# A change to a kernel

A Trainium2 kernel in raw Bass. Each change is traced through the code before it is run; then its result is given, and at the end why.

## The inputs

From the reference program:

~~~python
D_MODEL = 1024
BATCH = 1
SEQ = 256
DEPTH = 2
GRID_W = 64
CTX_LEN = 256
HEAD_DIM = 64
FOURIER_GROUPS = 4
FOURIER_GROUP_CH = 64
FOURIER_W = FOURIER_GROUPS * FOURIER_GROUP_CH
G_HEADS = 8
G_KV = 2
G_GROUP = G_HEADS // G_KV
W_HEADS = 4
W_KV = 2
W_GROUP = W_HEADS // W_KV
WINDOW = 128
Q_BLOCK = 128
N_BRANCH = 3
SPLIT_SIZES = (FOURIER_W,
               G_HEADS * HEAD_DIM, G_KV * HEAD_DIM, G_KV * HEAD_DIM,
               W_HEADS * HEAD_DIM, W_KV * HEAD_DIM, W_KV * HEAD_DIM,
               N_BRANCH * D_MODEL)
IN_W = sum(SPLIT_SIZES)
ROPE_THETA = 10000.0
N_EXPERTS = 16
CAPACITY_FACTOR = 2
EXPERT_FF = D_MODEL
EPS = 1e-6
NEG_INF = -1e30
DEPTH_2 = 1
CHUNK = 64
GLA_HEADS = 4
GLA_DK = 64
GLA_DV = 128
GLA_INNER = GLA_HEADS * GLA_DV
GLA_RANK = 16
GLA_GATE_NORM = 16.0
SSD_HEADS = 8
SSD_P = 64
SSD_N = 64
SSD_GROUPS = 2
SSD_INNER = SSD_HEADS * SSD_P
SSD_CONV_DIM = SSD_INNER + 2 * SSD_GROUPS * SSD_N
CONV_K = 3
D_MIX = GLA_INNER + SSD_INNER
def setup_inputs(seed=0):
    out = dict(first_inputs(seed))
    for name, value in second_inputs(seed + 1).items():
        if name != "x":
            out[name + "_2"] = value
    return out
def setup_inputs(seed=0):
    import zlib
    import numpy as np
    out = dict(_drawn_inputs(seed))
    spreads = {}
    factors = {'b_ada': 3.889,
     'norm1_g': 3.868,
     'q_norm_g': 8.0,
     'k_norm_g': 8.0,
     'sink': 8.0,
     'norm2_g': 2.735,
     'conv_b_2': 5.67,
     'gla_bg_f_2': 4.813,
     'gla_bg_b_2': 4.282,
     'd_skip_2': 4.48}
    for name, (base, spread) in spreads.items():
        noise = np.random.default_rng([zlib.crc32(name.encode()), seed]).standard_normal(out[name].shape)
        drawn = base * np.exp(spread * noise) if base else spread * noise
        out[name] = __import__('jax').numpy.asarray(drawn.astype(out[name].dtype))
    for name, factor in factors.items():
        out[name] = (out[name] * factor).astype(out[name].dtype)
    return out
~~~

## The kernel

This version passes the check below. Parts that the changes do not touch are left out, as marked.

~~~python
from contextlib import ExitStack
import numpy as np
import concourse.bass as bass
from concourse import mybir
F32 = mybir.dt.float32
ACT = mybir.ActivationFunctionType
ALU = mybir.AluOpType
AX = mybir.AxisListType.X
P = 128
D = 1024
KD = D // P
KH = KD // 2
# ... lines 13 to 29 left out
def constants():
# ... lines 31 to 64 left out
    for l in range(1, 8):
        half = 1 << (l - 1)
        lev.append(((j >> l) == (i >> l)) & (((j // half) & 1) != ((i // half) & 1)))
    put("levels", np.stack(lev, 1))
    return np.concatenate(parts, 1).astype(np.float32)
def mod_steps():
    early = [((0, 0), None), (None, (0, 0)), ((0, 1), None), (None, (0, 1))]
    first = {0: ((0, 2), None), 1: ((0, 3), None), 2: ((0, 4), (0, 3)), 3: ((0, 5), (0, 4)), 5: ((1, 0), None), 6: ((1, 1), (1, 0)),
             7: ((1, 2), (1, 1)), 8: ((1, 3), None), 9: ((1, 4), (1, 3)), 10: ((1, 5), None), 11: (None, (1, 4))}
    second = {0: ((2, 0), None), 1: ((2, 1), (2, 0)), 2: ((2, 2), (2, 1)), 3: ((2, 3), None), 4: ((2, 4), (2, 3)), 5: ((2, 5), (2, 4))}
    return early, {0: first, 1: second}
# ... lines 76 to 78 left out
    def step(self, name, k=1):
# ... lines 80 to 87 left out
        before = self.holder.get(r)
# ... lines 89 to 97 left out
def build(nc: bass.Bass, A, out):
    with ExitStack() as ctx:
# ... lines 100 to 108 left out
        S = Sems()
# ... lines 110 to 117 left out
        silu_pad = sb("silu_c", 78)
        silu_c = silu_pad[:, 0:48].rearrange("p (l k s) -> p l k s", l=3, k=KD)
# ... lines 120 to 126 left out
        banks = [ctx.enter_context(nc.psum_tensor(f"bank{i}", [P, 512], F32)) for i in range(2 * POOL)]
# ... lines 128 to 149 left out
        hT = area(0, KD, 512)
# ... lines 151 to 227 left out
        def big(w, c0, c1):
            return w[:, c0:c1].rearrange("(k p) n -> p k n", p=P)
# ... lines 230 to 237 left out
        EARLY_STEPS, LATE_STEPS = mod_steps()
# ... lines 239 to 277 left out
        BC = area(18944, 2, 512)
        XW = hT[:, :, SEQ:512]
        SS = hT[:, 0:2, SEQ:512]
        W = area(21504, 3, 512)
        intra = area(15872, 2, 512)
        prod2 = area(13824, 512)
        O = X[:, 2:4, :]
        oT2 = area(0, KD, SEQ)
        Y = area(4096, 2, D)
        gate3_b = area(8192, 2, D)
        y_junk = area(22528, 512)
        xn3 = area(10240, 2, D)
        h3T = area(12288, KD, SEQ)
        ffT = area(14336, FB, SEQ)
        ff_silu = area(19968, 2, SEQ)
        rows2 = sb("gla_ssd_gains", 648)
        gla_gain, ssd_gain, skip_gain = rows2[:, 0:128], rows2[:, 128:640], rows2[:, 640:648]
        wg = vec_in.rearrange("p (d h) n -> p d (h n)", d=2)
        dt_bias, neg_a = small[0:16, 100:101], small[0:16, 101:102]
        def load_block2(sp, load, load_cols, T, load_mod_step):
            due = T.step
            w = A["w_in_2"][0]
            load_cols(w, B_X, B_X + 512)
            load((lambda r: slot_view(r)[:, :, 0:272], big(w, B_X + 512, B_END)),
                 (lambda r: slot_view(r)[:, :, 272:304], big(w, B_LR, B_Z)))
            for c0 in (B_Q, B_V, B_R, B_Z):
                load_cols(w, c0, c0 + 512)
            for n in range(2):
                load_cols(A["w_out_2"][0], 512 * n, 512 * n + 512)
            for c0 in range(0, D_FF, 512):
                for name in ("w_gate_2", "w_up_2"):
                    load_cols(A[name][0], c0, min(c0 + 512, D_FF))
            for n in range(2):
                for k0 in range(0, FB, KD):
                    k1 = min(k0 + KD, FB)
                    src = A["w_down_2"][0][k0 * P:k1 * P, n * 512:n * 512 + 512].rearrange("(k p) n -> p k n", p=P)
                    load((lambda r, kk=k1 - k0: slot_view(r)[:, 0:kk, :], src))
        def pe_block2(pe, T, next_slot, release, turn, turn_streams, turn_half, bank, dense, broadcast_gate):
# ... lines 316 to 327 stand in the diff
                for par in range(2):
                    rows_ = slice(64 * par, 64 * par + 64)
                    pe.wait_ge(S("freeD"), due("freeD"))
                    b = bank_of("D", T.n["freeD"])
                    for t in range(2):
                        for blk in range(2):
                            at = (2 * t + blk) * P
                            i = 1 - t if cross else t
                            mm = pe.matmul(b[:, at:at + P], keys[rows_, blk, t * P:t * P + P], queries[rows_, blk, i * P:i * P + P],
                                           start=True, stop=True)
                    mm.then_inc(S("fullD"), 1)
# ... lines 339 to 345 stand in the diff
            for blk in range(2):
                rows_of("DA"[blk % 2], r, blk * P, P, 512)
            rows_of("D", r, 256, 16, 512)
            rows_of("D", r, 272, 32, 512)
            release("D")
            r = next_slot()
            pe.wait_ge(S(f"slot_landed{r}"), due(f"slot_landed{r}", 16))
            for blk in range(4):
                rows_of("D" if blk < 2 else "A", r, blk * P, P, SEQ if blk < 2 else 512)
            release("A")
            pe.wait_ge(S("lr_ready"), due("lr_ready"))
            pe.wait_ge(S("wg_landed"), due("wg_landed", 32))
            for d in range(2):
                for blk in range(2):
                    pe.wait_ge(S("freeD"), due("freeD"))
                    b = bank_of("D", T.n["freeD"])
                    pe.matmul(b[:, :], wg[0:32, d, blk * P:blk * P + P], lr_rows[0:32, :], start=True, stop=True)\
                        .then_inc(S("fullD"), 1)
            r = next_slot()
            pe.wait_ge(S(f"slot_landed{r}"), due(f"slot_landed{r}", 16))
            for t in range(2, TILES):
                dense("DA"[t % 2], t, r, hT)
            def own_tokens():
                held = r
                for name in "vrz":
                    if name != "v":
                        held = next_slot()
                        pe.wait_ge(S(f"slot_landed{held}"), due(f"slot_landed{held}", 16))
                    for t in range(2):
                        pe.wait_ge(S("freeA"), due("freeA"))
                        b = bank_of("A", T.n["freeA"])
                        for k in range(KD):
                            mm = pe.matmul(b[:, :], hT[:, k, t * P:t * P + P], slot_view(held)[:, k, :],
                                           start=(k == 0), stop=(k == KD - 1))
                            if k == KH - 1 and name != "z":
                                yield
                        mm.then_inc(S("fullA"), 1)
                        if t:
# ... lines 384 to 481 left out
                    for par in range(2):
                        h = 2 * blk + par
                        pe.matmul(b[:, h * P:h * P + P], att[:, par, (2 * t + blk) * P:(2 * t + blk + 1) * P],
                                  V2[:, t, h * P:h * P + P], start=False, stop=False)
                        mm = pe.matmul(b[:, h * P:h * P + P], att8[:, par, (2 * (1 - t) + blk) * P:(2 * (1 - t) + blk + 1) * P],
                                       V2[:, 1 - t, h * P:h * P + P], start=False, stop=(par == 1))
                mm.then_inc(S("fullD"), 1)
            for h in range(8):
                if h < 6:
                    row_out(h + 2)
                pe.wait_ge(S("w_ready"), due("w_ready"))
                pe.wait_ge(S("freeA"), due("freeA"))
                b = bank_of("A", T.n["freeA"])
                for t in range(2):
                    for j in range(2):
                        mm = pe.matmul(b[:, t * HD:t * HD + HD], W[:, h % 3, j * SEQ + t * P:j * SEQ + t * P + P],
                                       XS[:, j, h * HD:h * HD + HD], start=(j == 0), stop=(j == 1))
                mm.then_inc(S("fullA"), 1)
                if h in (1, 2):
                    next(own)
            pe.wait_ge(S("post_rows_ready"), 1)
            for g in range(2):
                for n in range(2):
                    q = 64 * g + 32 * n
                    b = bank("A")
                    pe.matmul(b[:, :], ident[q:q + 2, q:q + 1].to_broadcast([2, P]), gate_rows[q:q + 2, 2, :],
                              start=True, stop=True).then_inc(S("fullA"), 1)
            pe.wait_ge(S("o_ready"), due("o_ready"))
            turn_streams(O, range(2))
            pe.wait_ge(S("oT2_ready_dve"), due("oT2_ready_dve", 4))
            pe.wait_ge(S("oT2_ready_act"), due("oT2_ready_act", 4))
            halves = [next_slot(), next_slot()]
            for r in halves:
                pe.wait_ge(S(f"slot_landed{r}"), due(f"slot_landed{r}", 16))
            for t in range(2):
                for r in halves:
                    dense("D", t, r, oT2)
                    y_jobs.append(T.n["freeD"])
# ... lines 520 to 527 stand in the diff
                ru = next_slot()
                pe.wait_ge(S(f"slot_landed{ru}"), due(f"slot_landed{ru}", 16))
                for blk in range(min(4, (D_FF - c0) // P)):
                    pe.wait_ge(S("freeD"), due("freeD"))
# ... lines 532 to 537 stand in the diff
                    if c0 == 0 and blk == 0:
                        ff_first.append(T.n["freeD"])
                release("D", 2)
            pe.wait_ge(S("ffT_ready"), due("ffT_ready", FB))
            for n in range(2):
                pe.wait_ge(S("freeD"), due("freeD"))
                b0 = bank_of("D", T.n["freeD"])
                pe.wait_ge(S("freeD"), due("freeD"))
                b1 = bank_of("D", T.n["freeD"])
                bs = (b0, b1)
                y_jobs.extend((T.n["freeD"] - 1, T.n["freeD"]))
                for k0 in range(0, FB, KD):
                    r = next_slot()
                    pe.wait_ge(S(f"slot_landed{r}"), due(f"slot_landed{r}", 16))
                    for t in range(2):
                        for k in range(k0, min(k0 + KD, FB)):
                            mm = pe.matmul(bs[t][:, :], ffT[:, k, t * P:t * P + P], slot_view(r)[:, k - k0, :],
                                           start=(k == 0), stop=(k == FB - 1))
                            if k == FB - 1:
                                mm.then_inc(S("fullD"), 1)
                    pieces = 1
                    if k0 + KD >= FB:
                        release("D", 3)
        ff_first = []
        y_jobs = []
        def dve_block2(dve, T, modulate_stream):
            due = T.step
            def bc(v, n):
                return v.unsqueeze(2).to_broadcast([P, v.shape[1], n])
            modulate_stream(4, 0, hT)
            for t in range(2):
                dve.tensor_scalar(X[:, t, :], xg_rows[:, t, :], fin[:, 12 + 2 * t:13 + 2 * t], None, ALU.mult).then_inc(S("x1_ready"), 1)
                dve.wait_ge(S("x1_ready"), due("x1_ready"))
            def take_x(blk):
                dve.wait_ge(S("fullD"), due("fullD"))
                b = bank_of("D", T.n["fullD"])
                dve.tensor_copy(x_raw[:, blk, :], b[:, :]).then_inc(S("freeD"), 1)
                dve.wait_ge(S("freeD"), due("freeD"))
# ... lines 576 to 704 left out
            def level_args(l):
                half = 1 << (l - 1)
                v = lev[:, l % 2, :].rearrange("p (w b n two h) -> p w b n two h", w=2, b=2, two=2, h=half)
                def c(d, off):
                    return Cg[:, d, :, 0, off:off + 256].rearrange("p b (n two h) -> p b n two h", two=2, h=half)
                f1, f0, b0 = c(0, 1), c(0, 0), c(1, 0)
                mf = f0[:, :, :, 1, 0:1].to_broadcast([P, 2, 128 // half, half])
                mb = b0[:, :, :, 1, 0:1].to_broadcast([P, 2, 128 // half, half])
# ... lines 713 to 774 left out
                dve.tensor_tensor(bc_g[:, 0:4:3, :], tiles_[:, 0:4:3, :], C("after").unsqueeze(1).to_broadcast([P, 2, P]), ALU.mult).then_inc(S("dve_step"), 1)
# ... lines 776 to 909 left out
                dve.tensor_scalar(iv[:, t:t + 1], c, 1.0 / D, iv[:, t:t + 1] if n else EPS, ALU.mult, ALU.add).then_inc(S("dve_step"), 1)
                dve.wait_ge(S("dve_step"), due("dve_step"))
                if n:
                    dve.reciprocal(iv[:, t:t + 1], iv[:, t:t + 1]).then_inc(S("inv_ready"), 1)
                    dve.wait_ge(S("inv_ready"), due("inv_ready"))
                dve.tensor_tensor(Y[:, t, n * 512:n * 512 + 512], b[:, :], gate3_b[:, g, n * 512:n * 512 + 512], ALU.mult).then_inc(S("freeD"), 1)
                dve.wait_ge(S("freeD"), due("freeD"))
            def add_y(t, signal):
                dve.wait_ge(S("rstd_ready"), due("rstd_ready"))
                for n in range(2):
                    half = slice(n * 512, n * 512 + 512)
                    dve.scalar_tensor_tensor(out=X[:, t, half], in0=Y[:, t, half], scalar=rs[:, t:t + 1], in1=X[:, t, half],
                                             op0=ALU.mult, op1=ALU.add).then_inc(S(signal), 1)
                    dve.wait_ge(S(signal), due(signal))
            dve.wait_ge(S("gate3_ready"), due("gate3_ready"))
            for t in range(2):
                take_y(t, 0, 0)
                take_y(t, 1, 0)
                add_y(t, "x2_ready")
                for n in range(2):
                    dve.wait_ge(S("squares_ready"), due("squares_ready"))
                    dve.tensor_scalar(inv[:, t:t + 1], ss[:, 2 * t + n:2 * t + n + 1], 1.0 / D, inv[:, t:t + 1] if n else EPS,
                                      ALU.mult, ALU.add).then_inc(S("dve_step"), 1)
                    dve.wait_ge(S("dve_step"), due("dve_step"))
                dve.reciprocal(inv[:, t:t + 1], inv[:, t:t + 1]).then_inc(S("inv_ready"), 1)
                dve.wait_ge(S("inv_ready"), due("inv_ready"))
                dve.wait_ge(S("rstd_ready"), due("rstd_ready"))
                dve.tensor_scalar(xn3[:, t, :], X[:, t, :], rstd[:, t:t + 1], None, ALU.mult).then_inc(S("xn_ready"), 1)
                dve.wait_ge(S("xn_ready"), due("xn_ready"))
            modulate_stream(5, 0, h3T)
            for blk in range(FB):
                dve.wait_ge(S("fullD"), due("fullD"))
                b = bank_of("D", T.n["fullD"])
                dve.wait_ge(S("ff_silu_ready"), due("ff_silu_ready"))
                dve.tensor_tensor(ffT[:, blk, :], b[:, SEQ:512], ff_silu[:, blk % 2, :], ALU.mult).then_inc(S("ffT_ready"), 1)
                dve.wait_ge(S("ffT_ready"), due("ffT_ready"))
                dve.memset(flag, 0.0).then_inc(S("freeD"), 1)
                dve.wait_ge(S("freeD"), due("freeD"))
# ... lines 948 to 955 stand in the diff
            modulate_stream(4, 0, hT)
            act.wait_ge(S("x1_ready"), due("x1_ready", 2))
            for blk in (1, 3, 5):
                act.wait_ge(S("fullA"), due("fullA"))
                b = bank_of("A", T.n["fullA"])
                act.activation(x_raw[:, blk, :], b[:, :], ACT.Copy).then_inc(S("freeA"), 1)
                act.wait_ge(S("freeA"), due("freeA"))
                act.activation(flag_a, zero, ACT.Copy).then_inc(S("x_raw_ready_act"), 1)
                act.wait_ge(S("x_raw_ready_act"), due("x_raw_ready_act"))
            def log1p_exp_neg_abs(dst, src):
                act.activation(dst, src, ACT.Abs).then_inc(S("act_step"), 1)
                act.wait_ge(S("act_step"), due("act_step"))
                act.activation(dst, dst, ACT.Exp, scale=-1.0).then_inc(S("act_step"), 1)
                act.wait_ge(S("act_step"), due("act_step"))
                act.activation(dst, dst, ACT.Ln, bias=ones[0:dst.shape[0], :]).then_inc(S("act_step"), 1)
                act.wait_ge(S("act_step"), due("act_step"))
            act.wait_ge(S("dt_raw_ready"), due("dt_raw_ready"))
            act.wait_ge(S("block2_rows_landed"), 16 * N_ROWS2)
            log1p_exp_neg_abs(dt_rows[0:16, :], dt_raw[0:16, :])
            act.activation(neg_a, neg_a, ACT.Exp).then_inc(S("act_step"), 1)
            act.wait_ge(S("act_step"), due("act_step"))
            act.activation(flag_a, zero, ACT.Copy).then_inc(S("dt_log_ready"), 1)
            act.wait_ge(S("dt_log_ready"), due("dt_log_ready"))
            for blk in range(2):
                act.wait_ge(S("fullA"), due("fullA"))
                b = bank_of("A", T.n["fullA"])
                act.activation(kc[:, blk, :], b[:, :], ACT.Copy).then_inc(S("freeA"), 1)
                act.wait_ge(S("freeA"), due("freeA"))
            act.wait_ge(S("gates_raw_ready"), due("gates_raw_ready"))
            log1p_exp_neg_abs(gate_tmp, gates)
            act.activation(flag_a, zero, ACT.Copy).then_inc(S("gates_log_ready"), 1)
            act.wait_ge(S("gates_log_ready"), due("gates_log_ready"))
            act.wait_ge(S("conv_ready"), due("conv_ready", 6))
            for blk in range(6):
                act.activation(xbc[:, blk, :], xbc[:, blk, :], ACT.Silu, bias=vecs[:, 2, 80 + blk:81 + blk]).then_inc(S("act_step"), 1)
                act.wait_ge(S("act_step"), due("act_step"))
            act.activation(flag_a, zero, ACT.Copy).then_inc(S("xbc_ready"), 1)
# ... lines 993 to 1135 left out
            for t in range(2):
                for n in range(2):
                    act.wait_ge(S("out_ready_rows"), 2 * t + n + 1)
# ... lines 1139 to 1147 left out
        def _(pe):
# ... lines 1149 to 1163 left out
            def mod_step(cur, turned):
                if cur:
                    l, seg = cur
                    pe.wait_ge(S("freeD"), due("freeD"))
                    b = bank_of("D", T.n["freeD"])
                    r0 = next_slot()
                    pe.wait_ge(S(f"slot_landed{r0}"), due(f"slot_landed{r0}", 16))
                    r1 = next_slot()
                    pe.wait_ge(S(f"slot_landed{r1}"), due(f"slot_landed{r1}", 16))
                    for k in range(KH):
                        for half, r in ((0, r0), (1, r1)):
                            for n in range(2):
                                at = 64 * half + 32 * n
                                col = 2 * (KD * l + KH * half + k)
                                mm = pe.matmul(b[at:at + 32, :], silu_pad[:, col:col + 32], wide(r)[:, k, n * 512:n * 512 + 512],
                                               start=(k == 0), stop=(k == KH - 1))
                    mm.then_inc(S("fullD"), 1)
                    release("D", 2)
                if turned:
                    pe.wait_ge(S("seg_row_ready"), due("seg_row_ready"))
                    pe.wait_ge(S("freeD"), due("freeD"))
                    b = bank_of("D", T.n["freeD"])
                    for k in range(KD):
                        for n in range(2):
                            base = 64 * (turned[1] % 3)
                            q, pair = slice(base, base + 34), slice(base + 32 * n, base + 32 * n + 2)
                            if turned[0] < DEPTH and turned[1] > 2:
                                mm = pe.matmul(b[64 * n:64 * n + 64, 2 * k:2 * k + 2], row_tmp[q, k:512:KD], ident[q, pair], start=True, stop=True)
                            elif k // KH == n:
                                at = (k % KH) * P
                                mm = pe.matmul(b[:, 2 * k:2 * k + 2], row_tmp[q, at:at + P], ident[q, pair], start=True, stop=True)
                    mm.then_inc(S("fullD"), 1)
            def turn_streams(src, tiles, strided=False):
                for k in range(KD):
                    pool = "DA"[k % 2]
                    pe.wait_ge(S("free" + pool), due("free" + pool))
                    b = bank_of(pool, T.n["free" + pool])
                    for t in tiles:
                        mm = turn(b[:, t * P:t * P + P], src[:, t, every8(k) if strided else slice(k * P, k * P + P)])
                        if t == tiles[-1]:
                            mm.then_inc(S("full" + pool), 1)
            def dense(pool, t, r, lhs, c0=0, c1=512, ks=KD, signal=None):
                pe.wait_ge(S("free" + pool), due("free" + pool))
                b = bank_of(pool, T.n["free" + pool])
                for k in range(ks):
                    mm = pe.matmul(b[:, 0:c1 - c0], lhs[:, k, t * P:t * P + P], slot_view(r)[:, k, c0:c1],
                                   start=(k == 0), stop=(k == ks - 1))
                mm.then_inc(S("full" + pool), 1)
                return mm
            def broadcast_gate(l, g, streams):
                for s in range(streams):
                    for n in range(2):
                        q = 64 * g + 32 * n
                        rows_ = slice(q, q + 2)
                        pe.wait_ge(S("freeD"), due("freeD"))
                        b = bank_of("D", T.n["freeD"])
                        pe.matmul(b[:, :], ident[rows_, q + s:q + s + 1].to_broadcast([2, P]), gate_rows[rows_, l, :],
                                  start=True, stop=True).then_inc(S("fullD"), 1)
            def turn_half(src, s, pool, odd):
                if odd:
                    pe.wait_ge(S("xn_ready"), due("xn_ready", 2))
                for i in range(2):
                    b = bank(pool)
                    for j in range(2):
                        for t in range(2):
                            at, k = (2 * j + t) * P, 4 * i + 2 * j + odd
                            mm = turn(b[:, at:at + P], src[:, 2 * s + t, k * P:k * P + P])
                    mm.then_inc(S("full" + pool), 1)
# ... lines 1232 to 1237 stand in the diff
                weights = [next_slot(), next_slot(), next_slot()]
                def in_proj(u, t):
                    lone = t not in own
                    dense("DA"[t % 2], t, weights[u], hT, 256 if lone else 0, 512)
# ... lines 1242 to 1250 stand in the diff
                for t in own[1:]:
                    if t == 2:
                        wait_stream()
                    in_proj(0, t)
                release("A")
                if l:
                    wait_stream()
                for u in (1, 2):
                    pe.wait_ge(S(f"slot_landed{weights[u]}"), due(f"slot_landed{weights[u]}", 16))
                    for t in tiles:
                        in_proj(u, t)
                    release("A")
                if l == 0:
                    pe.wait_ge(S("const_landed"), 16)
                pe.wait_ge(S("fourier_in_dve"), due("fourier_in_dve"))
                pe.wait_ge(S("fourier_in_act"), due("fourier_in_act"))
                for s in range(len(own) // 2):
                    for c in range(2):
                        pe.wait_ge(S("freeD"), due("freeD"))
                        b = bank_of("D", T.n["freeD"])
                        for t in range(2):
                            mm = pe.matmul(b[:, :], Z[:, 2 * s + t, c * P:c * P + P], C("dft_pos", 2, 512)[:, t, :],
                                           start=(t == 0), stop=(t == 1))
                        mm.then_inc(S("fullD"), 1)
                    for c in range(2):
                        pe.wait_ge(S("four_ready"), due("four_ready"))
                        pe.wait_ge(S("freeA"), due("freeA"))
                        b = bank_of("A", T.n["freeA"])
                        pe.matmul(b[:, 0:SEQ], C("dft_cos"), four[:, c, 0:SEQ], start=True, stop=False)
                        pe.matmul(b[:, 0:SEQ], C("dft_nsin"), four[:, c, SEQ:512], start=False, stop=True)\
                            .then_inc(S("fullA"), 1)
                pe.wait_ge(S("z_ready_act"), due("z_ready_act"))
                pe.wait_ge(S("rope_ready"), due("rope_ready"))
                for t in tiles:
                    turn_k(t)
                for t in own:
                    turn_q(t, "DA"[t // 2])
                heads_out = attention(l, len(own) // 2)
                for n in range(2):
                    for br, ks in ((0, 2), (1, 4), (2, 2)):
                        rg = next_slot()
                        pe.wait_ge(S(f"slot_landed{rg}"), due(f"slot_landed{rg}", 16))
                        for t in own:
                            dense("A", t, rg, hT)
# ... lines 1295 to 1317 left out
                if l == 0:
                    dense("D", 2, r0, mT)
                    turn_tokens(0)
                    route, b = bank("D"), bank("D")
                    dense_half(b, 2, r1, mT, 0)
                    logits(l, 0, route)
                    dense_half(b, 2, r1, mT, 1)
                    turn_logits(0)
                    route, b = bank("D"), bank("D")
                    dense_half(b, 3, r0, mT, 0)
                    turn_aff(0, route)
                    dense_half(b, 3, r0, mT, 1)
                    route, b = bank("D"), bank("D")
                    dense_half(b, 3, r1, mT, 0)
                    turn_places(0, route)
                    dense_half(b, 3, r1, mT, 1)
                release("D", 2)
            def bank(pool):
                pe.wait_ge(S("free" + pool), due("free" + pool))
                return bank_of(pool, T.n["free" + pool])
            def dense_half(b, t, r, lhs, half):
                for k in range(KH * half, KH * half + KH):
                    mm = pe.matmul(b[:, :], lhs[:, k, t * P:t * P + P], slot_view(r)[:, k, :], start=(k == 0), stop=(k == KD - 1))
                if half:
                    mm.then_inc(S("fullD"), 1)
            def turn_tokens(s):
                pe.wait_ge(S("xn_ready"), due("xn_ready", 2))
                for i in range(4):
                    pool = "DA"[i % 2]
                    b = bank(pool)
# ... lines 1348 to 1352 left out
            def logits(l, s, b):
# ... lines 1354 to 1356 left out
                pe.wait_ge(S("hT_ready_dve"), due("hT_ready_dve", 2))
                pe.wait_ge(S("hT_ready_act"), due("hT_ready_act", 2))
# ... lines 1359 to 1363 left out
            def turn_logits(s):
                pe.wait_ge(S("logit_parts_ready"), due("logit_parts_ready"))
                b = bank("D")
# ... lines 1367 to 1379 left out
            def gather(s, ks, pools):
                for k in ks:
                    pool = pools[k % len(pools)]
                    b = bank(pool)
# ... lines 1384 to 1386 left out
            def turn_picks(s, pool):
                pe.wait_ge(S("pick_g_ready"), due("pick_g_ready"))
                for t in (2 * s, 2 * s + 1):
                    b = bank(pool)
# ... lines 1391 to 1393 left out
            def broadcast_gate2(l, streams):
                for s in range(streams):
                    for n in range(2):
                        q = 64 + 32 * n
                        b = bank("A")
                        pe.matmul(b[:, :], ident[q:q + 2, q + s:q + s + 1].to_broadcast([2, P]), gate_rows[q:q + 2, l, :],
                                  start=True, stop=True).then_inc(S("fullA"), 1)
            def turn_q(t, pool):
                for c0, pairs in ((GQ, 4), (WQ, 2)):
                    pe.wait_ge(S("free" + pool), due("free" + pool))
                    b = bank_of(pool, T.n["free" + pool])
                    for j in range(pairs):
                        mm = turn(b[:, j * P:j * P + P], Z[:, t, c0 + j * P:c0 + j * P + P])
# ... lines 1407 to 1412 left out
            def attention(l, streams):
# ... lines 1414 to 1426 left out
                for step, (s, t, grp) in enumerate(groups):
# ... lines 1428 to 1454 left out
                    if step in LATE_STEPS[l]:
                        mod_step(*LATE_STEPS[l][step])
                return T.n["freeA"]
            def experts(l):
# ... lines 1459 to 1468 left out
                logits(l, last, bank("D"))
# ... lines 1470 to 1474 left out
                turn_aff(last, bank("D"))
# ... lines 1476 to 1479 left out
                turn_places(last, bank("D"))
                pe.wait_ge(S("pick_ready"), due("pick_ready"))
                gather(last, range(KD), "DA")
# ... lines 1483 to 1490 left out
                def gate_up(e, half, banks_):
# ... lines 1492 to 1495 left out
                    for k in range(KH):
                        for n in range(2):
                            for c, r in ((0, rg), (64, ru)):
                                mm = pe.matmul(banks_[n][c:c + R, :], xgT[:, KH * half + k, e, 0:R], wide(r)[:, k, n * 512:n * 512 + 512],
                                               start=(half == 0 and k == 0), stop=(half == 1 and k == KH - 1))
                            if half == 1 and k == KH - 1:
                                mm.then_inc(S("fullD"), 1)
                    if half == 0:
# ... lines 1504 to 1512 left out
                def down(e):
# ... lines 1514 to 1516 left out
                    for half in range(2):
                        r = next_slot()
                        pe.wait_ge(S(f"slot_landed{r}"), due(f"slot_landed{r}", 16))
                        for k in range(KH):
                            for n in range(2):
                                mm = pe.matmul(b[64 * n:64 * n + R, :], hidT[:, KH * half + k, 0:R], wide(r)[:, k, n * 512:n * 512 + 512],
                                               start=(half == 0 and k == 0), stop=(half == 1 and k == KH - 1))
                        if half == 0:
# ... lines 1525 to 1527 left out
                def broadcast_final_gain():
                    pe.wait_ge(S("final_gain_landed"), 2 * 16)
                    for q in (0, 32):
                        b = bank("A")
# ... lines 1532 to 1539 left out
                if l == 0:
                    pe.wait_ge(S("freeA"), POOL + put_copied)
                pair = (next_bank(), next_bank())
                gate_up_jobs[l, 0] = T.n["freeD"] - 1
                gate_up(0, 0, pair)
                gate_up(0, 1, pair)
                for e in range(E):
                    turned = next_bank()
                    if e + 1 < E:
                        pair = (next_bank(), next_bank())
                        gate_up_jobs[l, e + 1] = T.n["freeD"] - 1
                        gate_up(e + 1, 0, pair)
                    turn_hidden(e, turned)
                    if e + 1 < E:
                        gate_up(e + 1, 1, pair)
                    if e % 4 == 0 and e:
                        pe.wait_ge(S("out_ready"), due("out_ready", 4))
                        scatter(e // 4 - 1)
                    if l and e == 6:
                        broadcast_final_gain()
                    down(e)
                if l:
                    turn_half(X, 1, "A", 1)
                    turn_half(X, 1, "A", 0)
                pe.wait_ge(S("out_ready"), due("out_ready", 4))
                scatter(3)
                slots.drop(RING)
            pe.wait_ge(S("ident_landed"), 16)
            pe.wait_ge(S("vecs0_landed"), 16 * N_VEC0)
            pe.wait_ge(S("small_ready"), due("small_ready"))
            b = bank("D")
            turn(b[:, 0:VEC_ROWS[0]], vec_in[0:VEC_ROWS[0], 0, :]).then_inc(S("fullD"), 1)
            pe.wait_ge(S("silu_c_ready"), due("silu_c_ready", 2))
            mod_step(*EARLY_STEPS[0])
            pe.wait_ge(S("vecs_landed"), 16 * (N_VEC - N_VEC0))
            b = bank("D")
            for v in range(1, 4):
                mm = turn(b[:, v * P:v * P + VEC_ROWS[v]], vec_in[0:VEC_ROWS[v], v, :])
# ... lines 1578 to 1587 stand in the diff
                experts(l)
            pe_block2(pe, T, next_slot, release, turn, turn_streams, turn_half, bank, dense, broadcast_gate)
        @block.sync
        def _(sp):
            T = Tally()
            due = T.step
            slots = Slots()
            def load(*pieces):
                r, before = slots.take()
                if before is not None:
                    signal, jobs = released[before]
                    sp.wait_ge(S(signal), jobs)
                elif r == RING:
                    sp.wait_ge(S("fullD"), picks_turned[0])
                for dst, src in pieces:
                    sp.dma_start(dst(r), src).then_inc(S(f"slot_landed{r}"), 16)
            def load_cols(w, c0, c1):
                wd = c1 - c0
                load((lambda r: slot_view(r)[:, :, 0:wd], big(w, c0, c1)))
            def load_mod_step(cur, turned):
                if cur:
                    w = LAYERS[cur[0]]["w_mod"][:, cur[1] * D:cur[1] * D + D].rearrange("(h k p) n -> h p k n", h=2, p=P)
                    for half in range(2):
                        load((lambda r: wide(r), w[half]))
            for step in EARLY_STEPS:
                load_mod_step(*step)
            sp.wait_ge(S("gate_rows_clear"), 1)
            for l, L in enumerate(LAYERS):
                for g in range(2):
                    for n in range(2):
                        src = L["b_mod"][L["row"], (2 + 3 * g) * D + 512 * n:(2 + 3 * g) * D + 512 * n + 512]
                        q = 64 * g + 32 * n
                        sp.dma_start(gate_rows[q:q + 2, l, :], src.partition_broadcast(2)).then_inc(S("gate_bias_landed"), 16)
            for l in range(DEPTH):
                w = A["w_in"][l]
                for u in range(3):
                    load_cols(w, 512 * u, 512 * u + 512)
                    if l == 0 and u == 1:
# ... lines 1626 to 1644 left out
                def load_gate_up(e):
                    for half in range(2):
                        for name in ("w_gate_e", "w_up_e"):
                            load((lambda r: wide(r), halves[name][e, half]))
# ... lines 1649 to 1651 left out
                for e in range(E):
                    if e + 1 < E:
                        load_gate_up(e + 1)
                    for half in range(2):
                        load((lambda r: wide(r), halves["w_down_e"][e, half]))
# ... lines 1657 to 1660 left out
        def _(dve):
# ... lines 1662 to 1677 left out
            def mod_step(cur, turned):
                if cur:
                    l, seg = cur
                    dve.wait_ge(S("fullD"), due("fullD"))
                    b = bank_of("D", T.n["fullD"])
                    if cur == (0, 2):
                        dve.wait_ge(S("gate_bias_landed"), due("gate_bias_landed", 12 * 16))
                    q = 64 * (seg // 3 if seg % 3 == 2 else seg % 3)
                    g = gate_rows[q:q + 34, l if seg % 3 == 2 else 3, :]
                    if seg % 3 == 2:
                        dve.tensor_tensor(g, b[0:34, :], g, ALU.add).then_inc(S("dve_step"), 1)
                    else:
                        dve.tensor_copy(g, b[0:34, :]).then_inc(S("dve_step"), 1)
                    dve.wait_ge(S("dve_step"), due("dve_step"))
                    dve.tensor_tensor(g, b[64:98, :], g, ALU.add).then_inc(S("freeD"), 1)
                    dve.wait_ge(S("freeD"), due("freeD"))
                    if seg % 3 != 2:
                        dve.memset(flag, 0.0).then_inc(S("seg_row_ready"), 1)
                        dve.wait_ge(S("seg_row_ready"), due("seg_row_ready"))
                if turned:
                    l, seg = turned
                    dve.wait_ge(S("fullD"), due("fullD"))
                    b = bank_of("D", T.n["fullD"])
                    col = mod_cols[:, 2 * l + seg // 3, 1 - seg % 3, :, :]
                    by_row = l < DEPTH and seg > 2
                    bias = (vec_rows[:, l, seg - 2, :] if by_row else vecs[:, l, 32 + 8 * seg:40 + 8 * seg]).unsqueeze(2).to_broadcast([P, KD, 2])
                    dve.tensor_tensor(col, b[:, 0:16].rearrange("p (k s) -> p k s", s=2), bias, ALU.add).then_inc(S("freeD"), 1)
                    dve.wait_ge(S("freeD"), due("freeD"))
                    if seg % 3 == 1:
                        gain = (vec_rows[:, l, 0, :] if by_row else vecs[:, l, 8 * (seg // 3):8 * (seg // 3) + 8]).unsqueeze(2).to_broadcast([P, KD, 2])
                        dve.scalar_tensor_tensor(out=col, in0=col, scalar=1.0, in1=gain, op0=ALU.add, op1=ALU.mult).then_inc(S("dve_step"), 1)
                        dve.wait_ge(S("dve_step"), due("dve_step"))
            def modulate(dst, which, streams):
                for k in range(0, KD, 2):
# ... lines 1712 to 1719 left out
                    dve.memset(flag, 0.0).then_inc(S("hT_ready_dve"), 1)
                    dve.wait_ge(S("hT_ready_dve"), due("hT_ready_dve"))
# ... lines 1722 to 1748 left out
            def rope(t, c0, n):
                z = Z[:, t, c0:c0 + n * HD].rearrange("p (h i two) -> p h i two", two=2, i=32)
# ... lines 1751 to 1767 left out
            def attention(l, streams):
# ... lines 1769 to 1794 left out
                for step, (s, t, grp) in enumerate(groups):
# ... lines 1796 to 1805 left out
                    if step - 1 in LATE_STEPS[l]:
                        mod_step(*LATE_STEPS[l][step - 1])
                    if step + 2 < len(groups):
                        take_scores(step + 2, *groups[step + 2])
                if len(groups) - 1 in LATE_STEPS[l]:
                    mod_step(*LATE_STEPS[l][len(groups) - 1])
                dve.wait_ge(S("fullA"), probs_turned_jobs[l, len(groups) - 1])
            def mixer(l):
# ... lines 1814 to 1836 left out
                modulate_stream(2 * l, 0, hT)
# ... lines 1838 to 1843 left out
                modulate_stream(2 * l, 1, hT)
# ... lines 1845 to 1930 left out
            def modulate_stream(which, s, dst):
                for i in range(2):
# ... lines 1933 to 1940 left out
                    dve.memset(flag, 0.0).then_inc(S("hT_ready_dve"), 1)
                    dve.wait_ge(S("hT_ready_dve"), due("hT_ready_dve"))
# ... lines 1943 to 1952 left out
            def modulate_tokens(l, s):
                for i in (0, 2):
# ... lines 1955 to 1962 left out
                    dve.memset(flag, 0.0).then_inc(S("hT_ready_dve"), 1)
                    dve.wait_ge(S("hT_ready_dve"), due("hT_ready_dve"))
# ... lines 1965 to 2175 left out
            mod_step(*EARLY_STEPS[0])
# ... lines 2177 to 2184 left out
            for step in EARLY_STEPS[1:]:
                mod_step(*step)
# ... lines 2187 to 2193 left out
        def _(act):
# ... lines 2195 to 2204 left out
            def modulate(dst, which, streams):
                for k in range(1, KD, 2):
# ... lines 2207 to 2213 left out
                    act.activation(flag_a, zero, ACT.Copy).then_inc(S("hT_ready_act"), 1)
                    act.wait_ge(S("hT_ready_act"), due("hT_ready_act"))
# ... lines 2216 to 2258 left out
            def mixer(l):
# ... lines 2260 to 2262 left out
                modulate_stream(2 * l, 0, hT)
# ... lines 2264 to 2266 left out
                modulate_stream(2 * l, 1, hT)
# ... lines 2268 to 2329 left out
            def modulate_stream(which, s, dst, odd=1):
                for i in range(2):
# ... lines 2332 to 2339 left out
                    act.activation(flag_a, zero, ACT.Copy).then_inc(S("hT_ready_act"), 1)
                    act.wait_ge(S("hT_ready_act"), due("hT_ready_act"))
# ... lines 2342 to 2363 left out
            def modulate_tokens(l, s):
                for i in (1, 3):
# ... lines 2366 to 2373 left out
                    act.activation(flag_a, zero, ACT.Copy).then_inc(S("hT_ready_act"), 1)
                    act.wait_ge(S("hT_ready_act"), due("hT_ready_act"))
# ... lines 2376 to 2386 left out
            def experts(l):
# ... lines 2388 to 2441 left out
                if l:
                    modulate_stream(4, 1, hT)
                    modulate_stream(4, 1, hT, 0)
# ... lines 2445 to 2474 left out
            def silu_conditions(l):
                for s in range(2):
                    act.activation(silu_c[:, l, :, s], vecs[:, l, 16 + 8 * s:24 + 8 * s], ACT.Silu).then_inc(S("silu_c_ready"), 1)
                    act.wait_ge(S("silu_c_ready"), due("silu_c_ready"))
# ... lines 2479 to 2517 left out
~~~

## The check

Each version is built for the chip and then run in the instruction-level simulator with its race detector on. The run must end, and the outputs must be finite and agree with the reference within bounds. A version can fail by a data race, a semaphore race, a deadlock, NaN or inf, wrong values, a read of memory that it has not written, or a refusal by the build. The simulator fills memory that was never written with NaN and refuses most reads of bytes that still belong to an earlier tile.

## Change 1, to the kernel above

~~~diff
--- before.py
+++ after.py
@@ -316,12 +316,14 @@
             due = T.step
             turn_half(xn, 0, "A", 1)
             turn_half(xn, 0, "D", 0)
-            pe.wait_ge(S("hT_ready_dve"), due("hT_ready_dve", 2))
-            pe.wait_ge(S("hT_ready_act"), due("hT_ready_act", 6))
-            def rows_of(pool, r, c0, m, n):
+            pe.wait_ge(S("hT_ready_act"), due("hT_ready_act", 4))
+            def rows_of(pool, r, c0, m, n, first=False):
                 pe.wait_ge(S("free" + pool), due("free" + pool))
                 b = bank_of(pool, T.n["free" + pool])
                 for k in range(KD):
+                    if first and k % KH == 0:
+                        pe.wait_ge(S("hT_ready_dve"), due("hT_ready_dve"))
+                        pe.wait_ge(S("hT_ready_act"), due("hT_ready_act"))
                     mm = pe.matmul(b[0:m, 0:n], slot_view(r)[:, k, c0:c0 + m], hT[:, k, 0:n], start=(k == 0), stop=(k == KD - 1))
                 mm.then_inc(S("full" + pool), 1)
             def level(keys, queries, cross):
@@ -339,7 +341,7 @@
             r = next_slot()
             pe.wait_ge(S(f"slot_landed{r}"), due(f"slot_landed{r}", 16))
             for blk in range(4):
-                rows_of("DA"[blk % 2], r, blk * P, P, 512)
+                rows_of("DA"[blk % 2], r, blk * P, P, 512, blk == 0)
             release("A")
             r = next_slot()
             pe.wait_ge(S(f"slot_landed{r}"), due(f"slot_landed{r}", 2 * 16))
@@ -520,8 +522,6 @@
             release("D", 2)
             turn_half(xn3, 0, "A", 1)
             turn_half(xn3, 0, "D", 0)
-            pe.wait_ge(S("hT_ready_dve"), due("hT_ready_dve", 2))
-            pe.wait_ge(S("hT_ready_act"), due("hT_ready_act", 2))
             for c0 in range(0, D_FF, 512):
                 rg = next_slot()
                 pe.wait_ge(S(f"slot_landed{rg}"), due(f"slot_landed{rg}", 16))
@@ -532,6 +532,9 @@
                     b = bank_of("D", T.n["freeD"])
                     for n, r in enumerate((rg, ru)):
                         for k in range(KD):
+                            if c0 == 0 and blk == 0 and n == 0 and k % KH == 0:
+                                pe.wait_ge(S("hT_ready_dve"), due("hT_ready_dve"))
+                                pe.wait_ge(S("hT_ready_act"), due("hT_ready_act"))
                             mm = pe.matmul(b[:, n * SEQ:n * SEQ + SEQ], slot_view(r)[:, k, blk * P:blk * P + P], h3T[:, k, :],
                                            start=(k == 0), stop=(k == KD - 1))
                     mm.then_inc(S("fullD"), 1)
@@ -948,8 +951,8 @@
             take_y(0, 0, 1)
             take_y(1, 0, 1)
             take_y(0, 1, 1)
+            add_y(0, "out_ready_rows")
             take_y(1, 1, 1)
-            add_y(0, "out_ready_rows")
             add_y(1, "out_ready_rows")
         def act_block2(act, T, square, root_tile, modulate_stream):
             due = T.step
@@ -1232,6 +1235,9 @@
             def wait_stream():
                 pe.wait_ge(S("hT_ready_dve"), due("hT_ready_dve", 2))
                 pe.wait_ge(S("hT_ready_act"), due("hT_ready_act", 2))
+            def wait_half_stream():
+                pe.wait_ge(S("hT_ready_dve"), due("hT_ready_dve"))
+                pe.wait_ge(S("hT_ready_act"), due("hT_ready_act"))
             def mixer(l):
                 tiles = range(TILES)
                 own = range(TILES) if l == 0 else range(2)
@@ -1242,9 +1248,11 @@
                 if l:
                     turn_half(xn, 0, "A", 1)
                 turn_half(xn, 0, "D", 0)
-                wait_stream()
                 pe.wait_ge(S(f"slot_landed{weights[0]}"), due(f"slot_landed{weights[0]}", 16))
-                in_proj(0, 0)
+                b = bank("D")
+                for half in range(2):
+                    wait_half_stream()
+                    dense_half(b, 0, weights[0], hT, half)
                 if l:
                     turn_half(xn, 1, "A", 1)
                 turn_half(xn, 1, "D", 0)
@@ -1578,10 +1586,10 @@
             mm.then_inc(S("fullD"), 1)
             mod_step(*EARLY_STEPS[1])
             turn_half(xn, 0, "A", 1)
+            pe.wait_ge(S("silu_c_ready"), due("silu_c_ready", 4))
+            mod_step(*EARLY_STEPS[2])
             turn_half(xn, 1, "A", 1)
-            pe.wait_ge(S("silu_c_ready"), due("silu_c_ready", 4))
-            for step in EARLY_STEPS[2:]:
-                mod_step(*step)
+            mod_step(*EARLY_STEPS[3])
             pe.wait_ge(S("router_pad_clear"), 1)
             for l in range(DEPTH):
                 mixer(l)
~~~

### Trace

1. The diff in order.
- `pe_block2`: the entry waits (dve +2, act +6) become act +4, and `rows_of` gains `first`, which waits dve +1 and act +1 at k=0 and k=4. The call sets it for `blk == 0`. Touches hT, D banks, hT_ready_*.
- Feed-forward: dve +2 and act +2 before the c0 loop become +1/+1 at k=0 and k=4 of the first n=0 group. Touches h3T.
- `dve_block2` end: `add_y(0)` moves ahead of `take_y(1, 1, 1)`. Touches rstd_ready, inv_ready, out_ready_rows, X, rs.
- `wait_half_stream` is added, and in `mixer` `in_proj(0, 0)` becomes `bank("D")` plus two `dense_half` calls.
- Early PE order: `mod_step(EARLY[2])` moves between the two `turn_half` calls on xn.

2. Counts at block 2's entry. ACT's earlier increments come from `modulate_stream(4, 1, hT)` and `modulate_stream(4, 1, hT, 0)`, two trips each: 4. Then `act_block2` runs `modulate_stream(4, 0, hT)`: 2 more. DVE's `modulate_stream(4, 0, hT)` gives 2. The new waits take act 4, then 5 and 6, and dve 1 and 2. Totals equal the old 6 and 2, so later uses of the tallies stay aligned. All increments of one semaphore come from one engine in program order, so a value has one meaning.

3. Does half i of a stream cover exactly k = 4i..4i+3? `turn_half` puts `k = 4 * i + 2 * j + odd` in bank i: for i=0, even k 0,2 and odd k 1,3; for i=1, 4,6 and 5,7. The modulate loop is `for i in range(2)` with one flag increment per trip. Its write lines are left out, but it consumes one bank per trip. The waits fall at k=0 and k=4 since KH=4. The matmul reads `hT[:, k, 0:512]`, both streams; stream 1 (columns 256 to 511) is covered by the up-front act +4, which counts both its odd and even parts. The reads at k=0..3 are therefore ordered.

4. Later readers of hT, among them rows_of for blk 1, 2, 3 and the dense calls, come after blk 0 on the same PE queue, hence after both waits. Can the wait at k=4 hang with a bank held open? DVE's second trip needs the second D turn bank, and ACT's the second A turn bank. Both turns were issued before `rows_of`. Neither needs fullD of blk 0. The freeD before that group comes from consumers of earlier D banks, so it does not wait on this group. No cycle. The group stays one start (k=0) to one stop (k=7) with no other matmul between.

5. Feed-forward: first trip c0=0, blk=0, n=0 waits at k=0 (1,1) and k=4 (2,2). For n=1 the condition is false, but that loop follows all of n=0, so h3T is complete. blk=1 and c0=512 add no wait. The instructions that now precede the waits are slot waits and `freeD`; these read no h3T. The freeD wait needs an earlier D bank free; DVE's `modulate_stream(5, 0, h3T)` frees its turn banks without this group. DVE takes blk 0's fullD only after that stream, so tally order is the same. `ff_first` records the same tally.

6. The tail of DVE. PE's order of final banks is n=0 (t0, t1), n=1 (t0, t1), matching take (0,0), (1,0), (0,1), (1,1). `add_y(0)` waits one `rstd_ready`. Its source is ACT's root for tile 0, which needs `inv_ready` from `take_y(0, 1, 1)`, already issued. Question: could ACT, before rooting tile 0, need something from `take_y(1, 1, 1)`? The ACT lines are left out. If ACT squares bank (t1,n1) first, that needs PE's fullD only. The PE's n=1 pair needs freeD from earlier jobs, and the final four D jobs fit in a pool of POOL banks or are freed by takes already issued. Only a root that waits for both tiles' inv_ready would close a cycle. The printed sequence of the first projection, `take_y(t, 1, 0)` then `add_y(t, ...)` inside one t loop, shows the root working per tile there. No cycle shown.

7. Does the earlier add break data? `add_y(0)` reads Y[:, 0] complete after (0,1), rs column 0, and X[:, 0]. `take_y(1, 1, 1)` writes Y[:, 1] and iv column 1: disjoint. The increments of out_ready_rows are still t0n0, t0n1, t1n0, t1n1, matching `2 * t + n + 1`. The rstd count for tile 1 is still the second.

8. Mixer. `in_proj(0, 0)`: lone is false since 0 is in own; it was `dense("D", 0, weights[0], hT, 0, 512)`: one freeD, one bank, k 0..7, one fullD. The replacement: `bank("D")` takes one freeD; `dense_half` half 0 runs k 0..3 with start at 0, half 1 runs k 4..7 with stop at 7 and increments fullD once. Same lhs `hT[:, k, 0:128]`, same 512-column slot. `bank` and `dense_half` are defined in the PE function before `mixer` is called, so the closures resolve.

9. Mixer waits: two calls of +1/+1 equal the old +2/+2, so the later `wait_stream` for stream 1 starts from the same tally. Taking `bank("D")` before the hT wait: its freeD comes from DVE freeing an older D bank, whose job was issued before. The bank is next in rotation as before, and DVE's fullD order is turns then projection. For l=1 the same holds.

10. Early order. EARLY[2] is `((0, 1), None)`, EARLY[3] `(None, (0, 1))`. D jobs remain mod(0,0), turn(0,0), mod(0,1), turn(0,1); the moved `turn_half` uses A only, and no ring slot. So slot releases and DVE's consecutive `EARLY_STEPS[1:]` stay aligned. xn_ready is taken 2 then 2, unchanged in order.

11. Could silu_c_ready's further 4 depend on `turn_half(xn, 1)`? ACT's silu reads vecs, which the PE's vec_in turns feed, and those precede. A bank of odd turns cannot be modulated before the (0,1) columns exist, which need EARLY[3], so ACT cannot be consuming that turn ahead of the silu by data need. ACT's order around it is left out. DVE's xn work, wherever it stands, precedes or is independent of its mod steps, whose loop is unbroken.

12. Weighing: all tallies are conserved, and each half-wait covers the k range read next. The riskiest new access is `hT[:, k, 0:512]` at k=0..3 after one dve increment. It is closed by `k = 4 * i + 2 * j + odd` with the flag increment per trip, plus the act +4 for stream 1. The residual risk is the unseen ACT order around `add_y(0)`. The forecast is a pass.

Verdict before the run: it passes the check (chance of passing: 88 in 100).

### Result

The version passed the check. It also gave the right result on a Trainium2 chip.

## Why change 1 passed

A near version failed with a data race:

~~~text
RaceCondition: Single-core race (core 0)
READ(silu_c) without proper synchronization with prior op WRITE(silu_c) which is Activation instruction #37, but this READ is only synchronized with Activation instructions through #36.
Prior Instruction I-10548 : ACT Activation wait:S[vecs_ready]>=1 out=[dt.float32@silu_c_set+16:[[78, 128], [2, 8]]] in=[dt.float32@vecs_set+144:[[512, 128], [1, 8]], 0, 1, 0] func=ActivationFunctionType.Silu  update:S[silu_c_ready]++1
[cut]
~~~

From that version to this one:

~~~diff
--- before.py
+++ after.py
@@ -1587,8 +1587,8 @@
             mod_step(*EARLY_STEPS[1])
             turn_half(xn, 0, "A", 1)
+            pe.wait_ge(S("silu_c_ready"), due("silu_c_ready", 4))
             mod_step(*EARLY_STEPS[2])
             turn_half(xn, 1, "A", 1)
             mod_step(*EARLY_STEPS[3])
-            pe.wait_ge(S("silu_c_ready"), due("silu_c_ready", 4))
             pe.wait_ge(S("router_pad_clear"), 1)
             for l in range(DEPTH):
~~~

The easiest place to break is the early PE order, where `pe.wait_ge(S("silu_c_ready"), due("silu_c_ready", 4))` stands immediately before `mod_step(*EARLY_STEPS[2])`. That step handles only layer 0, but it loads `silu_pad[:, col:col + 32]`, with `col = 2 * (KD * l + KH * half + k)` running from 0 to 14. The loads therefore span columns 0 to 45, including layer 1's columns 16 to 31 and most of layer 2's from 32. The two earlier increments cover layer 0; the further four cover layers 1 and 2.

In the near version the wait came after steps 2 and 3. The message names an Activation writing `silu_c` at offset 16, step 2, count 8: layer 1, s=0. Its reader was synchronized only through #36, while the write is #37. The message does not name the reader; it is likely a matmul of step 2, whose first load (columns 0 to 31) already covers that write. `EARLY_STEPS[3]` is `(None, (0, 1))` and reads no `silu_pad`.

The deciding rule is in the code and the message: a load must be ordered against every write to the columns its operand spans. Step 0 loads the same columns behind only two increments, so there the order has to come from the later writes, which wait for `vecs_ready`. The starting kernel had the same wait before its loop over `EARLY_STEPS[2:]`; the change keeps it ahead of step 2. The half-stream waits hold because totals and k ranges match.

The trace in hindsight. The forecast was right. Steps 2 to 5, 8 and 9 settle the half-stream counts from printed lines. The real risk of the early reorder was only half examined: step 10 counts only D jobs, ring slots and `xn_ready`, and step 11 treats `silu_c_ready` only as a possible hang; neither sets the 32-column load against the six increments, so the line that prevents the race is not named as its guard. Step 3 on the modulate writes, step 6 on ACT's roots and step 11 on ACT's early order rested on left-out lines; the pass leaves no fault there in this run, and the doubt over `add_y(0)` is settled for it.

To carry over. When a wait moves among matmul steps, compute the full column span of each operand slice, not the part the result uses, and check that the wait still precedes every load that overlaps another layer's writes and is not already ordered before them.
